# A change to a kernel

A Trainium2 kernel in raw Bass. Each change is traced through the code before it is run; then its result is given, and at the end why.

## The inputs

From the reference program:

~~~python
D_MODEL = 1024
BATCH = 1
SEQ = 1024
DEPTH = 1
GRID_W = 64
CTX_LEN = 256
HEAD_DIM = 64
ATTN_WIDTH = D_MODEL // 2
N_Q_HEADS = ATTN_WIDTH // HEAD_DIM
N_KV_HEADS = N_Q_HEADS // 4
Q_PER_KV = N_Q_HEADS // N_KV_HEADS
KV_WIDTH = N_KV_HEADS * HEAD_DIM
WINDOW = 128
BLOCK = 128
ROPE_BASE = 10000.0
RWKV_WIDTH = D_MODEL // 2
RWKV_HEAD_DIM = 64
RWKV_HEADS = RWKV_WIDTH // RWKV_HEAD_DIM
DECAY_LORA = 32
ICLR_LORA = 32
GATE_LORA = 96
RWKV_IN_WIDTH = 3 * RWKV_WIDTH + DECAY_LORA + ICLR_LORA + GATE_LORA
SHORT_CONV = 3
N_BRANCHES = 2
IN_WIDTH = ATTN_WIDTH + 2 * KV_WIDTH + RWKV_IN_WIDTH + N_BRANCHES * D_MODEL
D_FF = 4 * D_MODEL
N_MOD = 6
NORM_EPS = 1e-6
LNX_EPS = 1e-5 * RWKV_HEAD_DIM
IN_SPLITS = [ATTN_WIDTH, ATTN_WIDTH + KV_WIDTH, ATTN_WIDTH + 2 * KV_WIDTH,
             ATTN_WIDTH + 2 * KV_WIDTH + RWKV_IN_WIDTH]
DEPTH_2 = 2
SGU_HEADS = 4
SGU_HEAD_DIM = 64
SGU_W = SGU_HEADS * SGU_HEAD_DIM
CHUNK = 128
FNET_GROUPS = 4
FNET_GROUP_DIM = 64
V_DIM = 128
def setup_inputs(seed=0):
    out = dict(first_inputs(seed))
    for name, value in second_inputs(seed + 1).items():
        if name != "x":
            out[name + "_2"] = value
    return out
def setup_inputs(seed=0):
    import zlib
    import numpy as np
    out = dict(_drawn_inputs(seed))
    spreads = {}
    factors = {'ctx': 4.329,
     'norm1_g': 3.337,
     'sink': 64.0,
     'decay_w0': 3.139,
     'decay_w2': 3.361,
     'k_k': 8.0,
     'k_a': 2.74,
     'lnx_w': 8.0,
     'lnx_b': 8.0,
     'ctx_2': 7.539,
     'c_ctx_2': 3.0,
     'b_ada_2': 4.355,
     'sgu_norm_2': 8.0,
     'b_sgu_2': 8.0,
     'q_lora_norm_2': 8.0,
     'kv_lora_norm_2': 8.0,
     'q_norm_2': 8.0,
     'k_norm_2': 8.0}
    for name, (base, spread) in spreads.items():
        noise = np.random.default_rng([zlib.crc32(name.encode()), seed]).standard_normal(out[name].shape)
        drawn = base * np.exp(spread * noise) if base else spread * noise
        out[name] = jnp.asarray(drawn.astype(out[name].dtype))
    for name, factor in factors.items():
        out[name] = (out[name] * factor).astype(out[name].dtype)
    return out
~~~

## The kernel

This version passes the check below. Parts that the changes do not touch are left out, as marked.

~~~python
from contextlib import ExitStack
import numpy as np
import concourse.bass as bass
from concourse import mybir
F32 = mybir.dt.float32
I32 = mybir.dt.int32
U32 = mybir.dt.uint32
F32R = mybir.dt.float32r
ALU = mybir.AluOpType
ACT = mybir.ActivationFunctionType
AX = mybir.AxisListType
P = 128
# ... lines 13 to 22 left out
EPS = 1e-6
# ... lines 24 to 31 left out
    def sb(self, name, shape, dt=F32, side="left"):
        return self.stack.enter_context(self.nc.sbuf_tensor(f"{self.name}_{name}", shape, dt, side=side))
    def ps(self, name, shape, dt=F32):
        return self.stack.enter_context(self.nc.psum_tensor(f"{self.name}_{name}", shape, dt))
    def sem(self, name):
        self.sems.append(self.nc.alloc_semaphore(name=f"{self.name}_{name}"))
        return self.sems[-1]
# ... lines 39 to 46 left out
    def __init__(self, eng, sem, i=None, per=0):
        self.eng, self.sem, self.i, self.per, self.n = eng, sem, i, per, 0
# ... lines 49 to 63 left out
        self.parts = 0
    def load(self, eng, *sources):
        self.parts, c = len(sources), 0
# ... lines 67 to 81 left out
        self.both = [s.sb(x, [P, n, kt, P], dt) for x, dt in (("w", F32), ("w_hi", F32R), ("w_lo", F32R))]
# ... lines 83 to 109 left out
    def multiply(self, pe, b, ordinal, rhs, kt, spans, ps, rows=P, ready=None):
        pe.wait_ge(self.split_done[b], ordinal + 1)
        for c, (t0, n) in enumerate(spans):
# ... lines 113 to 131 left out
    W = 512
    BLOCK = 4 * W
    ALL = 6 * D // BLOCK
    def __init__(self, nc, s, ident, conds, w_ada, b_ada, mod, banks, ring=None, part=(0, ALL)):
        self.first, self.BLOCKS = part[0], part[1] - part[0]
        self.LOADS = self.BLOCKS * KT
        self.nc, self.ident, self.conds, self.w_ada, self.b_ada = nc, ident, conds, w_ada, b_ada
# ... lines 139 to 144 left out
        self.rows = s.sb("mod_rows", [P, self.BLOCKS, self.W])
# ... lines 146 to 211 left out
        rows = room[:, 0:TT * D].rearrange("p (t d) -> p t d", t=TT)
# ... lines 213 to 217 left out
        sq, rs, diag = s.sb("sq", [P, D]), s.sb("rs", [P, TT]), s.sb("diag", [P, TT, P])
# ... lines 219 to 222 left out
        squared, mean_done, rooted, inv_done, diag_done = (s.sem("squared"), s.sem("mean"), s.sem("rooted"),
                                                           s.sem("inv"), s.sem("diag"))
# ... lines 225 to 227 left out
        own = [[u for u in range(NU) if (u % 3 == 0) == (e == 0)] for e in range(2)]
# ... lines 229 to 327 left out
    def __init__(self, nc, s, ones, ident, groups, g_vec, ss, bc, work=None):
        self.nc, self.ones, self.ident, self.groups, self.g_vec, self.ss, self.bc = (nc, ones, ident, groups, g_vec,
                                                                                     ss, bc)
# ... lines 331 to 338 left out
        self.work, self.rs = work, s.sb("norm_rs", [P, self.TT])
        self.g_loaded, self.squared, self.added, self.summed, self.mean_done = (
            s.sem("norm_g"), s.sem("norm_squared"), s.sem("norm_added"), s.sem("norm_summed"), s.sem("norm_mean"))
        self.rooted, self.gain_done, self.inv_done, self.spread = (s.sem("norm_rooted"), s.sem("norm_gain"),
                                                                   s.sem("norm_inv"), s.sem("norm_spread"))
# ... lines 344 to 476 left out
        self.nc, self.ident, self.acc, self.gates, self.norm, self.banks = nc, ident, acc, gates, norm, banks
        self.rows = rooms
        assert len(self.rows) == 8
        self.tiles = [(k, t0, n) for t0, n in CHUNKS for k in range(KT)]
        self.loaded, self.turned, self.x_done = s.slots("row", T // P), s.sem("row_turned"), s.sem("x")
# ... lines 482 to 487 left out
        for u, (k, t0, n) in enumerate(self.tiles):
# ... lines 489 to 504 left out
        for u, (k, t0, n) in enumerate(self.tiles):
# ... lines 506 to 516 left out
        rows = s.sb("rows", [P, C // P, D])
        ss, bc, pc = s.ps("ss", [P, 512]), s.ps("bc", [P, 2, 512]), s.ps("pc", [P, C // P, KT, P])
        norm = Norm(nc, s, ones, ident, [(xT, 0, L, xT, None, None)], g_vec, ss, bc)
        side = beside(s, [s.ps("side", [P, 512])[:]])
        row_loaded, turned = s.slots("row"), s.sem("turned")
# ... lines 522 to 566 left out
def add_store(nc, name, ident, xT, acc, gate, out):
    TT = L // P
    with Stage(nc, name) as s:
        rows, res = s.sb("rows", [P, TT, D]), s.sb("res", [P, 4, D])
        gate_row = s.sb("gate_row", [P, D])
        pg, ps = s.ps("pg", [P, D]), s.ps("ps", [P, 3, D])
        row_loaded, gated, gate_ready, turned = (s.slots("row", TT), s.slots("gated"), s.sem("gate_ready"),
                                                 s.sem("turned"))
        spread, done, stored = s.sem("spread"), s.sem("done"), s.slots("stored", 4)
# ... lines 576 to 629 left out
def project_qkv(nc, name, cst, ident, h, w_in, qT, kT, v, spare, ahead):
    NT = 6
    with Stage(nc, name) as s:
# ... lines 633 to 637 left out
        pr = s.ps("pr", [P, 2, 512])
# ... lines 639 to 642 left out
        cos_done, v_done, v_read, chain_sem = s.sem("cos"), s.sem("v"), s.sem("v_read"), s.sem("chain")
# ... lines 644 to 849 left out
def window_attention(nc, name, cst, ident, qT, kT, v, sink, yT, ahead, source):
# ... lines 851 to 863 left out
    def base(n, j):
        return 0 if j == 0 else 1536 - P * len(keys(n, j))
    with Stage(nc, name) as s:
# ... lines 867 to 880 left out
        with nc.Block() as block:
# ... lines 882 to 890 left out
            def _(pe):
                def scores(u):
# ... lines 893 to 899 left out
                    parts = [(0, 256, l0, 256), (1, 1024, l0 + (P if three else 0), 256), (0, 0, c0, C), (1, 1280, c0, C)]
                    if three:
                        parts = [(0, 512, l0 + 256, P)] + parts + [(1, 896, l0, P)]
# ... lines 903 to 923 left out
                def weigh(u):
# ... lines 925 to 929 left out
                    for j in heads:
                        tiles = keys(n, j)
                        first = 0 if j == 0 else 10 - len(tiles)
# ... lines 933 to 954 left out
            def _(act):
                act.wait_ge(ready, 1)
                def exps(u):
# ... lines 958 to 960 left out
                    for j in heads:
                        N, c = P * len(keys(n, j)), base(n, j)
# ... lines 963 to 982 left out
            def _(dve):
# ... lines 984 to 987 left out
                def maxima(u):
# ... lines 989 to 1002 left out
                    for j in heads:
                        N, c = P * len(keys(n, j)), base(n, j)
# ... lines 1005 to 1042 left out
def prepare_recurrence(nc, name, cst, ident, rkv, lora_a, lora_b, k_k, gate_g2, kk, lora_in, g_dram):
    units = [(m, t0, n) for m in range(4) for t0, n in CHUNKS]
    TT = T // P
    first = [m * TT + t0 // P for m, t0, _ in units]
    with Stage(nc, name) as s:
        kvec, g2 = s.sb("kvec", [P, 4]), s.sb("g2", [96, 512])
        pick = s.sb("pick", [P, 2])
        sq, rs = s.sb("sq", [P, 3, 512]), s.sb("rs", [P, 4 * TT, 2])
        hg, gout = s.sb("hg", [96, L]), s.sb("gout", [P, 2, L])
        ss, bc, pg = s.ps("ss", [P, 4 * TT, 2]), s.ps("bc", [P, 3, 512]), s.ps("pg", [P, 2, 2, 512])
        loaded, scaled, squared, summed, picked = (s.sem("loaded"), s.sem("scaled"), s.sem("squared"),
                                                   s.sem("summed"), s.sem("picked"))
        clamped, rooted, inv_done, spread, keys_done = (s.sem("clamped"), s.sem("rooted"), s.sem("inv"),
# ... lines 1056 to 1150 left out
def recurrence(nc, name, eye, masks, reset, lora_w, ka, rkv, kk, lora_in, S, y, w):
# ... lines 1152 to 1166 left out
    with Stage(nc, name) as s:
# ... lines 1168 to 1188 left out
        with nc.Block() as block:
            @block.tensor
            def _(pe):
# ... lines 1192 to 1204 left out
                def turn(i, final):
                    def done(d, ins):
# ... lines 1207 to 1352 left out
            def _(dve):
# ... lines 1354 to 1368 left out
                def queries(i, ahead, d):
# ... lines 1370 to 1372 left out
                    for q, src in enumerate((kk[:, :, t], rkv[:, 0:4, t])):
                        last = nc.vector.tensor_tensor(b["kr"][:, :, :, q], src.rearrange("p m (h i) -> p m h i", i=RCH),
# ... lines 1375 to 1479 left out
        S = s.sb("S", [P, 2, 4, RCH])
# ... lines 1481 to 1526 left out
def recurrence_outputs(nc, name, cst, ident, rkv, lora_in, iclr_a0, iclr_a2, k_a, r_k, lnx_w, lnx_b, g_dram, y, ya,
                       beside):
    units = [(m, c) for m in range(4) for c in range(2)]
    LNX_EPS = 1e-5 * 64
    NU = len(units)
    with Stage(nc, name) as s:
# ... lines 1533 to 1535 left out
        sq, bon, a = s.sb("sq", [P, 2, 512]), s.sb("bon", [P, 2, 512]), s.sb("a", [P, 2, 512])
        th, yn = s.sb("th", [P, 2, 2, 512]), s.sb("yn", [P, 2, 512])
        pick, rs = s.sb("pick", [P, 2]), s.sb("rs", [P, 4 * NU, 2])
        pm, pb, pa = s.ps("pm", [P, 512]), s.ps("pb", [P, 512]), s.ps("pa", [P, 2, 512])
        ss = s.ps("ss", [P, 4 * NU, 2])
# ... lines 1541 to 1543 left out
        a_done, mean_done, bon_sum, picked = s.sem("a"), s.sem("mean"), s.sem("bon_sum"), s.sem("picked")
        tanh_done, added, affine, squared, summed = (s.sem("tanh"), s.sem("added"), s.sem("affine"), s.sem("squared"),
                                                     s.sem("summed"))
        centred, bon_done, bonus, eps_done, rooted, inv_done = (s.sem("centred"), s.sem("bon"), s.sem("bonus"),
                                                                s.sem("eps"), s.sem("rooted"), s.sem("inv"))
        spread, mixed, done = s.sem("spread"), s.sem("mixed"), s.sem("done")
# ... lines 1550 to 1553 left out
        bc = [pm[:], pb[:], pa[:, 0], pa[:, 1]]
# ... lines 1555 to 1763 left out
def add_gated(nc, *parts):
    def read_out(m, banks):
        for x, gate, t0, n in parts:
            own = flat(x[:, bass.ds(m, 1), 0:n])
            last = nc.vector.scalar_tensor_tensor(own, flat(banks)[:, t0:t0 + n], gate[:, bass.ds(m, 1)], own,
# ... lines 1769 to 1771 left out
class BranchAhead:
    def __init__(self, nc, name, dram, mats):
# ... lines 1774 to 1776 left out
        self.loaded = nc.alloc_semaphore(name=name + "_loaded")
# ... lines 1778 to 1784 left out
    at = {u: q for q, u in enumerate(UNITS)}
# ... lines 1786 to 1789 left out
        rows = s.sb("rows", [P, 4, D])
# ... lines 1791 to 1885 left out
def mlp(nc, name, ones, ident, groups, g_vec, w_up, w_down, xT, gate):
# ... lines 1887 to 1890 left out
    with Stage(nc, name) as s:
        hid = s.sb("hid_hi", [P, KT, L], F32R), s.sb("hid_lo", [P, KT, L], F32R)
        pos, sq = s.sb("pos", [P, 2, L]), s.sb("sq", [P, L])
        ps = s.ps("ps", [P, 2, 2, 512])
        ss, bc = s.ps("ss", [P, 512]), s.ps("bc", [P, 2, 512])
# ... lines 1896 to 1898 left out
        own = s.sb("norm_room", [P, 2, 512])
# ... lines 1900 to 1911 left out
        with nc.Block() as block:
# ... lines 1913 to 1967 left out
            def _(dve):
# ... lines 1969 to 1974 left out
                def up(b, q, i):
# ... lines 1976 to 1978 left out
                    nc.vector.tensor_tensor(sq[:], pos[:, b], pos[:, b], ALU.mult).then_inc(squared[b], 1)
# ... lines 1980 to 1989 left out
SGU_W, FNET_W, Q_LORA, KV_LORA, ROPE_W = 256, 256, 256, 128, 64
NOPE, VD, MH = 128, 128, 4
QK = NOPE + ROPE_W
MIX_F, MIX_Q = 512, 768
def project_mixers(nc, name, ones, ident, groups, sums_of, w_in, tokens, uT, vn, fT, pq, kvr, norm_parts, norm_rs):
    spans = [x for x in CHUNKS if x[0] < tokens]
    rows = tokens // P
# ... lines 1997 to 2000 left out
    with Stage(nc, name) as s:
        h = tuple(s.sb(x, [P, KT, T], F32R, RIGHT) for x in ("h_hi", "h_lo"))
        sq = s.sb("sq", [P, 2, SGU_W])
        ss = s.sb("ss", [P, rows])
        groups = [(*gr[:3], h, *gr[4:]) for gr in groups]
        bank = s.ps("bank", [P, 8, 512])
# ... lines 2007 to 2020 left out
        v_done, v_read, sums, eps_done, rooted, inv_done = (s.sem("v_done"), s.sem("v_read"), s.sem("sums"),
                                                            s.sem("eps"), s.sem("rooted"), s.sem("inv"))
        with nc.Block() as block:
# ... lines 2024 to 2043 left out
            def _(pe):
# ... lines 2045 to 2075 left out
                for t in range(rows):
                    if t == 1:
                        pe.wait_ge(latents.mean_done, len(norm_parts))
                    if t >= 2:
                        pe.wait_ge(v_read, t - 1)
# ... lines 2081 to 2085 left out
                    mm.then_inc(v_done, 1)
            @block.scalar
            def _(act):
# ... lines 2089 to 2104 left out
                for t in range(rows):
                    act.wait_ge(v_done, t + 1)
                    nc.scalar.activation(vn[:, t], pv[:, t % 2, 0:SGU_W], ACT.Gelu_apprx_tanh).then_inc(v_read, 1)
                for t in range(rows):
                    if t >= 2:
                        act.wait_ge(sums, t - 1)
                    else:
                        act.wait_ge(v_read, t + 1)
                    act.wait_ge(v_read, rows)
# ... lines 2114 to 2116 left out
                nc.scalar.activation(ss[:], ss[:], ACT.Sqrt).then_inc(rooted, 1)
                latents.roots(act)
            @block.vector
            def _(dve):
# ... lines 2121 to 2131 left out
                nc.vector.tensor_scalar(ss[:], ss[:], 1.0 / SGU_W, EPS, ALU.mult, ALU.add).then_inc(eps_done, 1)
                dve.wait_ge(rooted, 1)
                nc.vector.reciprocal(ss[:], ss[:]).then_inc(inv_done, 1)
                latents.inverses(dve)
                dve.wait_ge(inv_done, 1)
# ... lines 2137 to 2139 left out
class LatentNorms:
    def __init__(self, nc, s, ones, ident, parts, rs, sq, ss):
        self.nc, self.ones, self.ident, self.parts, self.rs, self.sq, self.ss = nc, ones, ident, parts, rs, sq, ss
        self.units = [(i, t0, n) for i, (_, _, _, _, spans) in enumerate(parts) for t0, n in spans]
        self.first = [sum(n for _, _, n in self.units[:u]) // P for u in range(len(self.units))]
        TT = sum(n for _, _, n in self.units) // P
# ... lines 2146 to 2148 left out
        self.squared, self.summed, self.mean_done, self.rooted, self.inv_done = (
            s.sem("lat_squared"), s.sem("lat_summed"), s.sem("lat_mean"), s.sem("lat_rooted"), s.sem("lat_inv"))
# ... lines 2151 to 2168 left out
    def means(self, dve):
        dve.wait_ge(self.summed, len(self.units))
        for i, (_, _, width, _, _) in enumerate(self.parts):
            c = slice(self.ends[i], self.ends[i + 1])
            self.nc.vector.tensor_scalar(self.rs[:, c], self.ss[:, c], 1.0 / width, EPS, ALU.mult, ALU.add
                                         ).then_inc(self.mean_done, 1)
    def roots(self, act):
        act.wait_ge(self.mean_done, len(self.parts))
        self.nc.scalar.activation(self.rs[:], self.rs[:], ACT.Sqrt).then_inc(self.rooted, 1)
    def inverses(self, dve):
        dve.wait_ge(self.rooted, 1)
        self.nc.vector.reciprocal(self.rs[:], self.rs[:]).then_inc(self.inv_done, 1)
    def enter(self, s, bc):
        self.bc, self.g = bc, s.sb("norm_g", [P, len(self.parts), 2])
        self.loaded, self.spread, self.done = s.sem("norm_loaded"), s.sem("norm_spread"), s.sem("norm_done")
# ... lines 2184 to 2187 left out
    def spreads(self, pe):
        for u, (_, _, n) in enumerate(self.units):
            if u >= 2:
                pe.wait_ge(self.done, u - 1)
# ... lines 2192 to 2197 left out
    def scale(self, dve):
        dve.wait_ge(self.loaded, 16 * len(self.parts))
        for u, (i, t0, n) in enumerate(self.units):
            dve.wait_ge(self.spread, u + 1)
            for k in range(self.parts[i][1]):
                own = self.parts[i][0][:, k, t0:t0 + n]
                last = self.nc.vector.scalar_tensor_tensor(own, own, self.g[:, i, k:k + 1], self.bc[:, u % 2, 0:n],
                                                           ALU.mult, ALU.mult)
            last.then_inc(self.done, 1)
class TokenGate:
    def __init__(self, nc, s, ident, uT, vn, sgu_norm, w_sgu, b_sgu, tokens, mixT, pT, pz):
        self.nc, self.ident, self.uT, self.vn, self.mixT, self.pT, self.pz = nc, ident, uT, vn, mixT, pT, pz
        self.sources, self.rows = (sgu_norm, w_sgu, b_sgu), tokens // P
# ... lines 2211 to 2213 left out
        self.loaded, self.turned, self.copied, self.mixed, self.z_done, self.done = (
            s.sem("gate_loaded"), s.sem("gate_turned"), s.sem("gate_copied"), s.sem("gate_mixed"), s.sem("gate_z"),
            s.sem("gate_done"))
# ... lines 2217 to 2232 left out
    def mix(self, pe):
        pe.wait_ge(self.copied, 1)
        for t in range(self.rows):
            if t >= 2:
                pe.wait_ge(self.z_done, t - 1)
            for h in range(4):
                r = slice(h % 2 * 64, h % 2 * 64 + 64)
# ... lines 2240 to 2242 left out
    def apply(self, dve):
        dve.wait_ge(self.loaded, 96)
        for t in range(self.rows):
            dve.wait_ge(self.mixed, t + 1)
            for m in range(2):
                last = self.nc.vector.scalar_tensor_tensor(self.z[:, t % 2, m], self.pz[:, t % 2, m * P:(m + 1) * P],
# ... lines 2249 to 2251 left out
            self.nc.vector.tensor_tensor(self.mixT[:, 0:2, t * P:(t + 1) * P], self.z[:, t % 2],
                                         self.uT[:, :, t * P:(t + 1) * P], ALU.mult).then_inc(self.done, 1)
class Fourier:
    def __init__(self, nc, s, cst, fT, seqs, mixT, sines, pz, pm, py, pmid):
        self.nc, self.cst, self.fT, self.mixT, self.sines = nc, cst, fT, mixT, sines
        self.pz, self.pm, self.py, self.pmid = pz, pm, py, pmid
# ... lines 2258 to 2268 left out
    def load(self, sp):
        sp.dma_start(self.d64[:], self.cst["dft64"]).then_inc(self.loaded, 16)
        with self.nc.allow_non_contiguous_dma("a column more than half a row"):
# ... lines 2272 to 2281 left out
        for q, (t0, n, h, _) in enumerate(self.HT):
# ... lines 2283 to 2287 left out
        for q, (t0, n, h, _) in enumerate(self.HT):
# ... lines 2289 to 2344 left out
    def write(self, dve):
        py, sines = self.py, self.sines
        for q, (t0, n, h, _) in enumerate(self.HT):
            dve.wait_ge(self.sines_read, q + 1)
            to = self.mixT[:, 2:4, t0:t0 + n]
            self.nc.vector.tensor_copy(to[:, :, h:h + 1], self.pmid[:, 0:2].unsqueeze(2))
            self.nc.vector.tensor_tensor(to[:, :, 0:h], py[:, 0:4:2, 0:h], sines[:, q, :, 0:h], ALU.add)
            self.nc.vector.tensor_tensor(to[:, :, n - 1:h:-1], py[:, 0:4:2, 1:h], sines[:, q, :, 1:h], ALU.subtract
                                         ).then_inc(self.written, 1)
def gate_and_fourier(nc, name, cst, ident, norms, gate_of, four_of, spare, n_seq, load_ahead):
    with Stage(nc, name) as s:
        bank = s.ps("bank", [P, 8, 512])
        sines = spare[:, 6 * 512:(6 + 2 * n_seq) * 512].rearrange("p (q m t) -> p q m t", q=n_seq, m=2)
        norms.enter(s, bank[:, 1:3])
        gate = TokenGate(nc, s, ident, *gate_of, bank[:, 3], bank[:, 4:6])
        four = Fourier(nc, s, cst, *four_of, sines, bank[:, 6:8], bank[:, 0], bank[:, 1:5], bank[:, 5])
        with nc.Block() as block:
# ... lines 2362 to 2368 left out
            def _(pe):
# ... lines 2370 to 2373 left out
                pe.wait_ge(norms.done, len(norms.units))
# ... lines 2375 to 2388 left out
            def _(pool):
                four.fold_odd(pool)
def heads(nc, name, cst, ident, kv, wv, v_loaded, room_wv, v, keys, queries, spare):
    parts = (keys, queries)
    units = [(j, t0, n, m) for j, part in enumerate(parts) for t0, n in part[6] for m in range(MH // 2)]
    W = 512
    N = len(units)
    part_end = [sum(1 for x in units if x[0] <= j) for j in range(2)]
# ... lines 2397 to 2405 stand in the diff
        return sum(x in turning for x in turns[:r])
    with Stage(nc, name) as s:
        s.sems.append(v_loaded)
        s.stack.callback(room_wv.close)
        wn = [s.sb(f"wn{j}", [P, parts[j][1], MH, P]) for j in range(2)]
        wr = s.sb("wr", [P, queries[1], 2, P])
        g, gr = s.sb("g", [P, 2]), s.sb("gr", [P, 2])
# ... lines 2413 to 2427 stand in the diff
        mean_done, rooted, inv_done, spread, done = (s.sem("mean"), s.sem("rooted"), s.sem("inv"), s.sem("spread"),
                                                     s.sem("done"))
        chain_sem = s.sem("chain")
        K_LOADS, Q_LOADS = 4 + MH, 3 + 2 * MH
        with nc.Block() as block:
            @block.sync
            def _(sp):
                for j, (part, loaded) in enumerate(zip(parts, (k_loaded, q_loaded))):
                    for h in range(MH):
                        sp.dma_start(wn[j][:, :, h], part[2](h)).then_inc(loaded, 16)
                    if part[3] is not None:
                        for h in range(MH):
                            sp.dma_start(wr[:, :, h // 2, h % 2 * 64:h % 2 * 64 + 64], part[3](h)).then_inc(loaded, 16)
                    with nc.allow_non_contiguous_dma("vectors into columns"):
                        sp.dma_start(g[:, j:j + 1], part[5][0:NOPE].rearrange("(p k) -> p k", k=1)
                                     ).then_inc(loaded, 16)
                        for h in range(2):
                            sp.dma_start(gr[h * 64:h * 64 + 64, j:j + 1],
                                         part[5][NOPE:QK].rearrange("(p k) -> p k", k=1)).then_inc(loaded, 16)
                    if j == 0:
                        sp.dma_start(rot[:], cst["rot2"]).then_inc(k_loaded, 16)
                        for i, t0 in enumerate(tables):
                            sp.dma_start(cos[:, i], cst["cos2"][:, t0:t0 + W]).then_inc(tables_loaded, 16)
                            sp.dma_start(sin[:, i], cst["sin2"][:, t0:t0 + W]).then_inc(tables_loaded, 16)
            @block.tensor
            def _(pe):
                pe.wait_ge(v_loaded, 16)
                for t in range(T // P):
                    if t >= 2:
                        pe.wait_ge(v_read, t - 1)
                    nc.tensor.matmul(pr[:, t % 2], kv[:, 0, t * P:(t + 1) * P], wv[:].rearrange("p h c -> p (h c)"),
                                     start=True, stop=True).then_inc(v_done, 1)
                def pr_free(r):
                    if r < 2:
                        pe.wait_ge(v_read, T // P)
# ... lines 2463 to 2466 left out
                def project_unit(u):
                    j, t0, n, m = units[u]
                    latent, kt = parts[j][:2]
# ... lines 2470 to 2472 left out
                    for h in range(2):
                        for k in range(kt):
                            mm = nc.tensor.matmul(pn[:, u % 2, h, 0:n], wn[j][:, k, 2 * m + h],
                                                  latent[:, k, t0:t0 + n], start=(k == 0), stop=(k == kt - 1))
                    mm.then_inc(nope_done, 1)
                    if projected(u):
                        r = turns.index(u)
                        pr_free(r)
                        for k in range(kt):
                            mm = nc.tensor.matmul(pr[:, r % 2, 0:n], wr[:, k, m], latent[:, k, t0:t0 + n],
                                                  start=(k == 0), stop=(k == kt - 1))
                        mm.then_inc(rope_done, 1)
                def turn(u):
                    n, r = units[u][2], turns.index(u)
                    if not projected(u):
                        pr_free(r)
                    pe.wait_ge(scaled, r + 1)
                    nc.tensor.matmul(pr[:, r % 2, 0:n], rot[:], raw[:, r % 2, 0:n], start=True, stop=True
# ... lines 2491 to 2521 stand in the diff
                for u in range(N):
                    if u + 1 < N:
                        project_unit(u + 1)
                    sums(u)
                    if u in turning:
                        turn(u)
# ... lines 2528 to 2539 stand in the diff
                    act.wait_ge(v_done, t + 1)
                    nc.scalar.activation(v[:, t], pr[:, t % 2], ACT.Copy).then_inc(v_read, 1)
                for u, (j, t0, n, m) in enumerate(units):
                    if u == part_end[0] + 2:
                        roots(act, 0)
                    act.wait_ge(q_loaded if j else k_loaded, 16 * (Q_LOADS if j else K_LOADS))
                    nope, rope = parts[j][7:9]
                    act.wait_ge(kept, u + 1)
                    if u >= 2:
                        act.wait_ge(summed, u - 1)
                    nc.scalar.activation(sq[:, u % 2, :, 0:n], nope[:, 2 * m:2 * m + 2, t0:t0 + n], ACT.Square)
                    r = turns.index(u) if u in turns else None
                    if projected(u):
                        act.wait_ge(rope_done, u - part_end[0] + 1)
                        src = pr[:, r % 2, 0:n]
                    else:
                        src = parts[j][4][:, t0:t0 + n]
                    nc.scalar.activation(sqr[:, u % 2, 0:n], src, ACT.Square).then_inc(squared, 1)
                    if r is not None:
                        if u not in turning:
                            to = rope[:, m, t0:t0 + n]
                        else:
                            to = raw[:, r % 2, 0:n]
                            if r >= 2 and turning_before(r - 1):
                                act.wait_ge(rope_out, turning_before(r - 1))
                        nc.scalar.activation(to, src, ACT.Copy, scale=gr[:, j:j + 1]).then_inc(scaled, 1)
# ... lines 2566 to 2580 stand in the diff
                    dve.wait_ge(nope_done, u + 1)
                    nc.vector.tensor_copy(parts[j][7][:, 2 * m:2 * m + 2, t0:t0 + n], pn[:, u % 2, :, 0:n]
# ... lines 2583 to 2594 stand in the diff
                        keep(u + 1)
                    if u == part_end[0]:
                        means(0)
                    if u == part_end[0] + 3:
                        inverses(0)
                    if u in turning:
                        q, r = turning.index(u), turns.index(u)
                        dve.wait_ge(turned, q + 1)
                        if q >= 2:
                            dve.wait_ge(rope_out, q - 1)
                        nc.vector.tensor_tensor(side[:, q % 2, 0:n], pr[:, r % 2, 0:n], sin[:, t0 // W, 0:n], ALU.mult
                                                ).then_inc(side_done, 1)
                means(1)
                dve.wait_ge(rope_out, len(turning))
                dve.wait_ge(scaled, len(turns))
                dve.wait_ge(k_loaded, 16 * K_LOADS)
                dve.wait_ge(q_loaded, 16 * Q_LOADS)
                for i, u in enumerate(order):
                    j, t0, n, m = units[u]
                    if i == 1:
# ... lines 2615 to 2624 stand in the diff
                pool.wait_ge(tables_loaded, 32 * len(tables))
                for q, u in enumerate(turning):
                    j, t0, n, m = units[u]
                    own = raw[:, turns.index(u) % 2, 0:n]
                    pool.wait_ge(turned, q + 1)
                    chain(nc.gpsimd.tensor_tensor(own, own, cos[:, t0 // W, 0:n], ALU.mult))
                    pool.wait_ge(side_done, q + 1)
                    nc.gpsimd.tensor_tensor(parts[j][8][:, m, t0:t0 + n], own, side[:, q % 2, 0:n], ALU.add
                                            ).then_inc(rope_out, 1)
def attend(nc, name, ident, q_nope, q_rope, k_nope, k_rope, v, q0, blocks, k0, mixT, ahead=None, source=None):
    NK = T - k0
# ... lines 2636 to 2639 left out
    SC = QK ** -0.5
    PAIRS = [(n, hp) for n in range(blocks) for hp in range(MH // 2)]
    heads = (0, 1)
    with Stage(nc, name) as s:
# ... lines 2644 to 2653 left out
        with nc.Block() as block:
            @block.sync
            def _(sp):
                if ahead is not None:
                    ahead.load(sp, source)
            @block.gpsimd
            def _(pool):
                if ahead is not None:
                    ahead.split(pool)
            @block.tensor
            def _(pe):
# ... lines 2665 to 2668 left out
                def scores(u):
                    n, hp = PAIRS[u]
                    t = slice(q0 + n * P, q0 + (n + 1) * P)
# ... lines 2672 to 2677 left out
                    for c, w in key_spans:
                        for j in heads:
                            r = slice(j * 64, j * 64 + 64)
# ... lines 2681 to 2733 left out
            def _(dve):
# ... lines 2735 to 2757 left out
                for u in range(len(PAIRS)):
# ... lines 2759 to 2763 left out
                    for j in heads:
                        dve.wait_ge(sums[j], u + 1)
                        x = u % 2 * 2 + j
                        chain(nc.vector.reciprocal(inv[:, x:x + 1], total[:, j:j + 1]))
# ... lines 2768 to 2778 left out
def first_mixers(nc, cst, ident, ones, a, scratch, mod, next_mod, branches):
    w_in = a["w_in"][0]
    c_rw = WQ + 2 * WKV
    def sb(stack, name, shape, dt=F32):
        return stack.enter_context(nc.sbuf_tensor(name, shape, dt))
    y = branches.enter_context(nc.sbuf_tensor("y", [P, 4, L], F32, side=RIGHT))
    with ExitStack() as recur:
        lora_in = sb(recur, "lora_in", [65, T])
        rkv = sb(recur, "rkv", [P, 12, T])
        with ExitStack() as with_h:
            lora_a, lora_b = flat(y[:])[:, 0:T], flat(y[:])[0:32, T:2 * T]
            h = sb(with_h, "h_hi", [P, KT, T], F32R), sb(with_h, "h_lo", [P, KT, T], F32R)
            first_norm(nc, "first", ident, a["x"][0], a["ctx"][0], a["norm1_g"][0], (a["c"][0], a["c_ctx"]),
# ... lines 2792 to 2815 left out
    def sb(stack, name, shape, dt=F32):
        return stack.enter_context(nc.sbuf_tensor(name, shape, dt))
# ... lines 2818 to 2831 left out
E_N, FE = 16, 512
FT = FE // P
def choose_tokens(nc, name, ones, ident, norm_groups, w_router, groups, idx, gain, quarter_idx, h_dram, acc_dram,
                  load_ahead, beside=None):
    hT = norm_groups[0][3]
    rows = sum(g[1] for g in groups) // P
# ... lines 2838 to 2842 left out
    A, B, X = slice(0, 32), slice(32, 64), slice(64, 96)
    with Stage(nc, name) as s:
# ... lines 2845 to 2850 left out
        first, ahead = s.sb("first", [P, E_N]), s.sb("ahead", [P, E_N])
# ... lines 2852 to 2869 left out
        with nc.Block() as block:
# ... lines 2871 to 2957 left out
            def _(dve):
# ... lines 2959 to 2996 left out
                for part, (t0, _) in zip((A, B, X), SPANS):
                    to = lists[part, :, ::-1] if part == B else lists[part]
# ... lines 2999 to 3043 left out
def run_experts(nc, name, ident, groups, idx, gain, quarter_idx, h_dram, acc_dram, raw_up, w_down):
    caps = [g[2] for g in groups]
    NG = len(groups)
    assert caps in ([P], [P, 32])
# ... lines 3048 to 3053 left out
    with Stage(nc, name) as s:
# ... lines 3055 to 3074 left out
        with nc.Block() as block:
# ... lines 3076 to 3094 left out
            def _(pool):
# ... lines 3096 to 3104 left out
                def scatter(e):
# ... lines 3106 to 3109 left out
                    for n in range(NG):
                        to, y, own = (quarters, ys4, quarter_idx) if n else (acc_dram, ys, idx[:, 0])
# ... lines 3112 to 3266 left out
            def _(dve):
# ... lines 3268 to 3289 left out
                def hidden(e):
                    dve.wait_ge(silu_done, e + 1)
                    last = nc.vector.tensor_tensor(hid[:, 0:FE], act_g[:, 0:FE], pU[:], ALU.mult)
                    if NG == 2:
                        last = nc.vector.tensor_tensor(hid[:, FE:FE + P], act_g[:, FE:FE + P], pC[:, P:2 * P], ALU.mult)
# ... lines 3295 to 3321 left out
def second_layer(nc, cst, ident, ones, a, scratch, layer, before, mod, next_mod, xT, cT):
# ... lines 3323 to 3326 left out
    def sb(stack, name, shape, dt=F32, side="left"):
        return stack.enter_context(nc.sbuf_tensor(nm + name, shape, dt, side=side))
    w_in, w_uq, w_ukv = a["w_in_2"][layer], a["w_uq_2"][layer], a["w_ukv_2"][layer]
    with ExitStack() as mixing:
# ... lines 3331 to 3366 left out
        parts = [(xT, col(mod, 2), 0, L)] + ([] if last else [(cT, col(mod, 2, 1), L, C)])
# ... lines 3368 to 3388 left out
        def sb(name, shape):
            return stack.enter_context(nc.sbuf_tensor(name, shape, F32))
        ident, ones = sb("ident", [P, P]), sb("ones", [P, P])
# ... lines 3392 to 3407 left out
def constants():
# ... lines 3409 to 3412 left out
    row, col = pos // 64, pos % 64
# ... lines 3414 to 3475 left out
~~~

## The check

Each version is built for the chip and then run in the instruction-level simulator with its race detector on. The run must end, and the outputs must be finite and agree with the reference within bounds. A version can fail by a data race, a semaphore race, a deadlock, NaN or inf, wrong values, a read of memory that it has not written, or a refusal by the build. The simulator fills memory that was never written with NaN and refuses most reads of bytes that still belong to an earlier tile.

## Change 1, to the kernel above

~~~diff
--- before.py
+++ after.py
@@ -2397,9 +2397,13 @@
     turns = [u for u, (j, _, _, m) in enumerate(units) if parts[j][4] is None or m == 0]
     turning = [u for u in turns if units[u][1] < L]
     order = [u if parts[units[u][0]][4] is None else u ^ 1 for u in range(N)]
-    first = [sum(x[2] for x in units[:u]) // P for u in range(N)]
-    columns = [0] + [sum(x[2] for x in units[:e]) // P for e in part_end]
+    base = [2 * (u - (part_end[0] if units[u][0] else 0)) for u in range(N)]
+    QUARTERS = range(4)
+    MOST = max(part_end[0], N - part_end[0])
+    assert units[0][2] == W and units[part_end[0]][2] == W
     tables = [t0 for t0, _ in LAT]
+    def part_ends(u):
+        return u + 1 in part_end
     def projected(u):
         return parts[units[u][0]][3] is not None
     def turning_before(r):
@@ -2413,15 +2417,17 @@
         cos, sin, rot = s.sb("cos", [P, 2, W]), s.sb("sin", [P, 2, W]), s.sb("rot", [P, P])
         raw, side = s.sb("raw", [P, 2, W]), s.sb("side", [P, 2, W])
         sqr = s.sb("sqr", [P, 2, W])
-        pick = s.sb("pick", [P, 4, 2])
+        pick = s.sb("pick", [P, 3, 66])
         sq = spare[:, 0:4 * W].rearrange("p (a b t) -> p a b t", a=2, b=2)
-        rs = s.sb("rs", [P, columns[2], 2])
+        rs, couples = s.sb("rs", [P, 2, P]), s.sb("couples", [P, MOST, P])
         bank = s.ps("bank", [P, 8, 512])
         pn = bank[:, 0:4].rearrange("p (a h) t -> p a h t", a=2)
         pr = bank[:, 4:6]
-        ss = [bank[:, 6 + j, 0:2 * (columns[j + 1] - columns[j])].rearrange("p (c h) -> p c h", h=2) for j in range(2)]
+        ss = [bank[:, 6 + j, 0:P] for j in range(2)]
+        bc = bank[:].rearrange("p (a c) (b t) -> p a c b t", a=2, t=P)
         k_loaded, q_loaded, tables_loaded = s.sem("k_loaded"), s.sem("q_loaded"), s.sem("tables")
-        v_done, v_read, picked = s.sem("v_done"), s.sem("v_read"), s.sem("picked")
+        v_done, v_read, cleared, picked = s.sem("v_done"), s.sem("v_read"), s.sem("cleared"), s.sem("picked")
+        coupled = s.sem("coupled")
         nope_done, rope_done, squared, kept = s.sem("nope"), s.sem("rope"), s.sem("squared"), s.sem("kept")
         summed, scaled, turned, side_done, rope_out = (s.sem("summed"), s.sem("scaled"), s.sem("turned"),
                                                        s.sem("side"), s.sem("rope_out"))
@@ -2491,31 +2497,33 @@
                                      ).then_inc(turned, 1)
                 def sums(u):
                     j, _, n, _ = units[u]
+                    w, r = n // 4, base[u]
                     pe.wait_ge(squared, u + 1)
-                    for c in range(n // P):
-                        t = slice(c * P, (c + 1) * P)
-                        for i, (x, p) in enumerate(((sq[:, u % 2, 0, t], 0), (sq[:, u % 2, 1, t], 1),
-                                                    (sqr[:, u % 2, t], 3 - j))):
-                            mm = nc.tensor.matmul(ss[j][:, first[u] - columns[j] + c], x, pick[:, p], start=(i == 0),
-                                                  stop=(i == 2))
+                    for i, (x, row, p) in enumerate(((sq[:, u % 2, 0], r, 0), (sq[:, u % 2, 1], r + 1, 0),
+                                                     (sqr[:, u % 2], r, 2 - j))):
+                        for c in QUARTERS:
+                            mm = nc.tensor.matmul(ss[j][32 * c:32 * c + 32, 0:w], pick[:, p, 32 - row:64 - row],
+                                                  x[:, c * w:(c + 1) * w], start=(r + i == 0),
+                                                  stop=(part_ends(u) and i == 2), tile_position=(0, 32 * c))
                     mm.then_inc(summed, 1)
                 def put_back(j):
                     pe.wait_ge(inv_done, j + 1)
                     for i in range(part_end[0] if j else 0, part_end[j]):
                         u = order[i]
-                        n = units[u][2]
+                        w, r = units[u][2] // 4, base[u]
+                        if i == 1:
+                            pe.wait_ge(mean_done, 2)
                         if i >= 2:
                             pe.wait_ge(done, i - 1)
-                        for h in range(2):
-                            for c in range(n // P):
-                                nc.tensor.matmul(pn[:, i % 2, h, c * P:(c + 1) * P],
-                                                 rs[:, first[u] + c, h:h + 1].to_broadcast([P, P]), ident,
-                                                 start=True, stop=True)
-                        for c in range(n // P):
-                            for h in range(2):
-                                mm = nc.tensor.matmul(pr[h * 64:h * 64 + 64, i % 2, c * P:(c + 1) * P],
-                                                      rs[:, first[u] + c, h:h + 1].to_broadcast([P, 64]), ident,
-                                                      start=True, stop=True, tile_position=(0, h * 64))
+                        for b in range(3):
+                            for c in QUARTERS:
+                                q = slice(32 * c, 32 * c + 32)
+                                if b < 2:
+                                    rows = ident[q, 32 * c + r + b:32 * c + r + b + 1].to_broadcast([32, P])
+                                else:
+                                    rows = couples[q, r // 2]
+                                mm = nc.tensor.matmul(bc[:, i % 2, c, b, 0:w], rows, rs[q, j, 0:w], start=True,
+                                                      stop=True)
                         mm.then_inc(spread, 1)
                 pe.wait_ge(picked, 1)
                 project_unit(0)
@@ -2528,12 +2536,12 @@
                 pe.wait_ge(kept, N)
                 pe.wait_ge(side_done, len(turning))
                 pe.wait_ge(scaled, len(turns))
+                pe.wait_ge(coupled, 4)
                 put_back(0)
                 put_back(1)
             def roots(act, j):
                 act.wait_ge(mean_done, j + 1)
-                own = rs[:, columns[j]:columns[j + 1]]
-                nc.scalar.activation(own, own, ACT.Sqrt).then_inc(rooted, 1)
+                nc.scalar.activation(rs[:, j], rs[:, j], ACT.Sqrt).then_inc(rooted, 1)
             @block.scalar
             def _(act):
                 for t in range(T // P):
@@ -2566,15 +2574,17 @@
                 roots(act, 1)
             @block.vector
             def _(dve):
-                nc.vector.memset(pick[:, 0, 0:1], 1.0)
-                nc.vector.memset(pick[:, 0, 1:2], 0.0)
-                nc.vector.memset(pick[:, 1, 0:1], 0.0)
-                nc.vector.memset(pick[:, 1, 1:2], 1.0)
-                nc.vector.memset(pick[0:64, 2, 0:1], 1.0)
-                nc.vector.memset(pick[64:P, 2, 0:1], 0.0)
-                nc.vector.memset(pick[0:64, 2, 1:2], 0.0)
-                nc.vector.memset(pick[64:P, 2, 1:2], 1.0)
-                nc.vector.memset(pick[:, 3], 0.5).then_inc(picked, 1)
+                nc.vector.memset(pick[:], 0.0).then_inc(cleared, 1)
+                dve.wait_ge(cleared, 1)
+                nc.vector.memset(pick[:, 0, 32:33], 1.0)
+                nc.vector.memset(pick[0:64, 1, 32:33], 1.0)
+                nc.vector.memset(pick[64:P, 1, 33:34], 1.0)
+                nc.vector.memset(pick[:, 2, 32:34], 0.5).then_inc(picked, 1)
+                for c in QUARTERS:
+                    q = slice(32 * c, 32 * c + 32)
+                    nc.vector.tensor_copy(couples[q].rearrange("p a (h i) -> p (a h) i", h=2),
+                                          ident[q, 32 * c:32 * c + 2 * MOST].unsqueeze(2).to_broadcast([32, 2 * MOST, 64])
+                                          ).then_inc(coupled, 1)
                 dve.wait_ge(tables_loaded, 32 * len(tables))
                 def keep(u):
                     j, t0, n, m = units[u]
@@ -2583,12 +2593,10 @@
                                           ).then_inc(kept, 1)
                 def means(j):
                     dve.wait_ge(summed, part_end[j])
-                    nc.vector.tensor_scalar(rs[:, columns[j]:columns[j + 1]], ss[j], 1.0 / QK, EPS, ALU.mult, ALU.add
-                                            ).then_inc(mean_done, 1)
+                    nc.vector.tensor_scalar(rs[:, j], ss[j], 1.0 / QK, EPS, ALU.mult, ALU.add).then_inc(mean_done, 1)
                 def inverses(j):
                     dve.wait_ge(rooted, j + 1)
-                    own = rs[:, columns[j]:columns[j + 1]]
-                    nc.vector.reciprocal(own, own).then_inc(inv_done, 1)
+                    nc.vector.reciprocal(rs[:, j], rs[:, j]).then_inc(inv_done, 1)
                 keep(0)
                 for u, (j, t0, n, m) in enumerate(units):
                     if u + 1 < N:
@@ -2615,10 +2623,13 @@
                         inverses(1)
                     nope, rope = parts[j][7:9]
                     dve.wait_ge(spread, i + 1)
-                    own = nope[:, 2 * m:2 * m + 2, t0:t0 + n]
-                    nc.vector.scalar_tensor_tensor(own, own, g[:, j:j + 1], pn[:, i % 2, :, 0:n], ALU.mult, ALU.mult)
-                    src = rope[:, m if parts[j][4] is None else 0, t0:t0 + n]
-                    nc.vector.tensor_tensor(rope[:, m, t0:t0 + n], src, pr[:, i % 2, 0:n], ALU.mult).then_inc(done, 1)
+                    for h in range(2):
+                        own = nope[:, 2 * m + h, t0:t0 + n].rearrange("p (c t) -> p c t", c=4)
+                        nc.vector.scalar_tensor_tensor(own, own, g[:, j:j + 1], bc[:, i % 2, :, h, 0:n // 4],
+                                                       ALU.mult, ALU.mult)
+                    to, src = (rope[:, x, t0:t0 + n].rearrange("p (c t) -> p c t", c=4)
+                               for x in (m, m if parts[j][4] is None else 0))
+                    nc.vector.tensor_tensor(to, src, bc[:, i % 2, :, 2, 0:n // 4], ALU.mult).then_inc(done, 1)
             @block.gpsimd
             def _(pool):
                 chain = Chain(pool, chain_sem)
~~~

### Trace

1. Hunks, all in `heads`.
- `first`/`columns` give way to `base`, `QUARTERS`, `MOST`, `part_ends`.
- `pick` becomes [P,3,66], `rs` [P,2,P], new `couples` [P,MOST,P]; `ss[j]` is `bank[:, 6+j, 0:P]`; `bc` views all 8 banks; new semaphores `cleared`, `coupled`.
- `sums`: 12 matmuls a unit, `pick` stationary, column tiles `(0, 32*c)`.
- `put_back`: K=32 matmuls from partitions `32c` into `bc`; new wait `mean_done, 2` at `i == 1`.
- PE waits `coupled, 4`.
- `roots`, `means`, `inverses` act on the whole `rs[:, j]`.
- DVE builds `pick` and `couples`.
- The final DVE loop reads `bc` in place of `pn`, `pr`.

2. Units. T = 1280 (1024 + 256). `CHUNKS` is left out; `assert units[0][2] == W` and `t0 // W` fit spans 512, 512, 256. That gives 6 key units and 4 or 6 query units, MOST = 6, `base` = 0, 2, ..., 10. w = 128 for n = 512, 64 for n = 256. Rows r and r+1 reach 11, under 32.

3. `pick`. Slice `32 - row:64 - row` is 32 columns wide: 32:64 at row 0, 21:53 at row 11, inside 66. Column 32 lands at output row `row`, column 33 at `row+1`. For j = 0, p = 2: 0.5 on all partitions for both rows, as the old `3 - j` = 3. For j = 1, p = 1: partitions 0:64 to row r, 64:128 to row r+1, as the old index 2. Are the ones ordered after the zero fill? `memset(pick[:], 0.0).then_inc(cleared, 1)` and `dve.wait_ge(cleared, 1)` order them. The four later memsets touch disjoint bytes. `picked` rides on the last only, and PE waits `picked, 1`; the Trainium skill page "PSUM — Partial Sum Buffer" gives the VectorE queue as strict FIFO with engine-attached increments firing on completion. Memset starts are partitions 0 and 64.

4. Accumulation in `sums`. `start=(r + i == 0)` holds only for a part's first unit, i = 0, once per c. Does c = 1's start clear c = 0's bits? That PSUM page limits the zero region to the bank times the quadrants written, and M = 32 at partition 32c is one quadrant; each quadrant starts itself. The first unit has n = 512, so all 128 columns of all 32 rows are written (rows 1 to 31 with zeros) and their bits set. Middle unit u = 2: rows 4, 5 get sums, other rows add 0. Last unit u = 5, n = 256: columns 0:64 only, with `stop`. Columns 64:128 of rows 8 to 11 hold 0. If the last unit is narrow, no matmul with `stop` writes columns 64:128; the same page says `last_mm` has no effect on the chip. Column tile `32*c` matches the output start; operands are SBUF fp32 from partition 0, K = 128. Column tiles may share a bank.

5. `means`, `roots`, `inverses`. `means(0)` waits `summed, part_end[0]` and reads bank 6 while PE accumulates in bank 7: different banks. All of `ss[j]` was written in step 4. Unused cells give 0/192 + 1e-6, root 1e-3, reciprocal 1000: finite. This matters because `put_back` contracts over all 32 rows, and 0 × 1000 = 0. Waits `mean_done j+1`, `rooted j+1`, `inv_done j+1` keep their counts, one increment per part.

6. `couples`. `p a (h i) -> p (a h) i` gives [32, 12, 64]; the source `ident[q, 32c:32c+12]` broadcast is [32, 12, 64]. So `couples[q, a, h*64+i]` is 1 on row 2a+h. With a = r//2, output partitions 0:64 take row r, 64:128 row r+1, the layout of the old `pr[h*64:...]`. Input and output start at the same partition 32c. Four increments meet `pe.wait_ge(coupled, 4)`, before the first read. `ident` is written in an earlier stage, in lines left out.

7. `bc` map. `bank[:]` is [P, 8, 512]; `(a c)` with a = 2 gives bank 4a + c, `(b t)` gives columns 128b. Slot 0 is banks 0 to 3, slot 1 banks 4 to 7. b = 0, 1, 2 use columns 0:384. Do different row tiles write one bank? The PSUM page forbids that concurrently. Row tile c writes only bank 4a + c, so the four concurrent tiles sit in four banks, and the three writes into one bank come from the same row tile. Each has `start=True`, clearing bits but not data, with nothing accumulating. `rows` and `rs[q, j, 0:w]` both start at partition 32c; K = 32, M = 128. No `tile_position` is passed; how the builder derives it is not printed. Broadcast stationary operands keep the [K, P] form with step 0 in the free dimension only.

8. Bank reuse at i = 0 (banks 0 to 3, the old `pn`). `pe.wait_ge(kept, N)` covers every `keep` read. PE writes from `project_unit` completed earlier, since `kept` follows `nope_done`.

9. Bank reuse at i = 1 (banks 4 to 7). Banks 4, 5 are `pr`: DVE reads are covered by `side_done, len(turning)`, ACT reads by `scaled, len(turns)`, whose Copy follows the Square on the same queue, and `v_read` through `pr_free`. Banks 6, 7 are `ss`: can i = 1 overwrite bank 7 before `means(1)` reads it? `pe.wait_ge(mean_done, 2)` at `i == 1` blocks that, and also orders the last `sums` matmuls before the row-tiled writes of i = 1. Deadlock? `means(1)` comes before DVE's first `spread` wait and needs only `summed, N`, issued before `put_back`. The wait is satisfiable.

10. Ring. i ≥ 2 waits `done, i - 1`: i = 2 waits for DVE trip 0, which read banks 0 to 3. Meanwhile trip 1 reads banks 4 to 7. `done` rides on the last of three DVE reads. In `put_back(1)`, i starts at 6, slot 0, waits `inv_done, 2` and `done, 5`. `inverses(1)` runs at DVE i = 1, after `roots(act, 1)`; it writes `rs[:, 1]` while PE reads `rs[q, 0]`, disjoint bytes. `spread` rides on the last matmul; matmuls complete in program order.

11. Final DVE loop. `own` is [P, 4, n/4]; `bc[:, i%2, :, h, 0:n//4]` is [P, 4, n/4] with a step of 512 elements inside one [P, 8, 512] tensor. Token c·w + t matches `x[:, c*w:(c+1)*w]` in `sums`. One PSUM tensor input per instruction. The two h instructions write disjoint heads. For keys, `order` gives u^1, so m = 1 reads `rope[:, 0]` before m = 0 overwrites it; PE uses the same `order[i]` and `base[u]`.

12. Space. `rs` 1 KiB, `couples` 3 KiB, `pick` 792 bytes: about 4.4 KiB of growth; the total cannot be formed. PSUM stays 8 banks.

13. Weighing. No step found a fault. The riskiest new access is the i = 1 write over banks 6 and 7, closed by `pe.wait_ge(mean_done, 2)`; next the row-tiled writes, kept apart by bank 4a + c. Residual risks are a build refusal over the unstated tile position or SBUF room, and the columns of step 4 that no matmul with `stop` writes. The version is expected to pass.

Verdict before the run: it passes the check (chance of passing: 66 in 100).

### Result

The version passed the check. It also gave the right result on a Trainium2 chip.

## Why change 1 passed

A near version failed with a data race:

~~~text
RaceCondition: Serialization hazard (Pool instruction with Q7 core 0 reading SBUF partitions 32-47 then Pool instruction with Q7 core 2 reading SBUF partitions 32-47): the earlier instruction is Pool instruction #557 and engine Pool is only synchronized with Pool instructions through #555 when the current instruction issues; two Q7 cores both reading, or both writing, the same 16 SBUF partitions at the same time can corrupt data and hang the Pool engine (seen on trn2 hardware). Make the Pool engine wait for the earlier instruction's completion before it issues the current one.
Earlier instruction:
[cut]
~~~

From that version to this one (the hunks that bear on the fault; 3 others are left out):

~~~diff
--- before.py
+++ after.py
@@ -2579,4 +2581,9 @@
                 nc.vector.memset(pick[64:P, 1, 33:34], 1.0)
                 nc.vector.memset(pick[:, 2, 32:34], 0.5).then_inc(picked, 1)
+                for c in QUARTERS:
+                    q = slice(32 * c, 32 * c + 32)
+                    nc.vector.tensor_copy(couples[q].rearrange("p a (h i) -> p (a h) i", h=2),
+                                          ident[q, 32 * c:32 * c + 2 * MOST].unsqueeze(2).to_broadcast([32, 2 * MOST, 64])
+                                          ).then_inc(coupled, 1)
                 dve.wait_ge(tables_loaded, 32 * len(tables))
                 def keep(u):
@@ -2617,16 +2624,14 @@
                     nope, rope = parts[j][7:9]
                     dve.wait_ge(spread, i + 1)
-                    own = nope[:, 2 * m:2 * m + 2, t0:t0 + n]
-                    nc.vector.scalar_tensor_tensor(own, own, g[:, j:j + 1], pn[:, i % 2, :, 0:n], ALU.mult, ALU.mult)
-                    src = rope[:, m if parts[j][4] is None else 0, t0:t0 + n]
-                    nc.vector.tensor_tensor(rope[:, m, t0:t0 + n], src, pr[:, i % 2, 0:n], ALU.mult).then_inc(done, 1)
+                    for h in range(2):
+                        own = nope[:, 2 * m + h, t0:t0 + n].rearrange("p (c t) -> p c t", c=4)
+                        nc.vector.scalar_tensor_tensor(own, own, g[:, j:j + 1], bc[:, i % 2, :, h, 0:n // 4],
+                                                       ALU.mult, ALU.mult)
+                    to, src = (rope[:, x, t0:t0 + n].rearrange("p (c t) -> p c t", c=4)
+                               for x in (m, m if parts[j][4] is None else 0))
+                    nc.vector.tensor_tensor(to, src, bc[:, i % 2, :, 2, 0:n // 4], ALU.mult).then_inc(done, 1)
             @block.gpsimd
             def _(pool):
                 chain = Chain(pool, chain_sem)
-                for c in QUARTERS:
-                    q = slice(32 * c, 32 * c + 32)
-                    nc.gpsimd.tensor_copy(couples[q].rearrange("p a (h i) -> p (a h) i", h=2),
-                                          ident[q, 32 * c:32 * c + 2 * MOST].unsqueeze(2).to_broadcast([32, 2 * MOST, 64])
-                                          ).then_inc(coupled, 1)
                 pool.wait_ge(tables_loaded, 32 * len(tables))
                 for q, u in enumerate(turning):
~~~

The near version and this one build `couples` with the same four copies, one for each `c in QUARTERS`, on different engines. The near version issued them as `nc.gpsimd.tensor_copy(couples[q]...)` back to back, each incrementing `coupled`, with no wait between them on the Pool queue. The message names a Pool instruction whose core 0 reads partitions 32-47, then one whose core 2 reads the same partitions, with Pool synchronized only through #555 and the earlier one #557. Cores count from the operand's start partition, so core 0 on 32-47 fits the `c = 1` copy, which reads `ident[q, ...]` from partition 32. The later instruction is not named. By the same count, core 2 on 32-47 puts its start at partition 0, like the first `nc.gpsimd.tensor_tensor(own, own, cos...)`, whose waits are `tables_loaded` and `turned`, neither of them `coupled`.

The rule comes from the message: two Q7 cores reading the same 16 partitions at once can corrupt data and hang Pool. The Trainium skill page "GPSIMD Engine Reference" states that consecutive Pool instructions are no barrier between cores.

This version issues the copies as `nc.vector.tensor_copy`, so the printed Pool loop keeps only operands starting at partition 0. `pe.wait_ge(coupled, 4)` still orders all four copies before `put_back` reads `couples`.

The trace in hindsight. The forecast was right. Step 6 covered the copies the near version failed on: shapes [32, 12, 64], one start partition 32c for input and output, four increments against `coupled, 4`. It did not note that VectorE, unlike Pool, keeps them clear of the Q7 core hazard. Steps 7 and 9 closed the row-tile and bank-reuse risks. Step 2 rested on left-out `CHUNKS` for spans 512, 512, 256 and MOST = 6; step 6 on the left-out writer of `ident`; step 9 on the partly left-out `pr_free`. The pass settles the unstated tile position, the SBUF room and the columns 64:128 that no matmul with `stop` writes; the chip run also gave the right result.

To carry over. When a change adds Pool instructions whose operands start at partitions other than 0, count the Q7 cores from each start partition. Check that a wait on the earlier instruction's completion separates any two in which different cores read, or write, the same 16 partitions.
